# A change to a kernel

A Trainium2 kernel in raw Bass. Each change is traced through the code before it is run; then its result is given, and at the end why.

## The inputs

From the reference program:

~~~python
D_MODEL = 1024
BATCH = 1
SEQ = 256
DEPTH = 2
DEC_BATCH = 8
DEC_SEQ = 16
PAST_LEN = 128
CHUNK = 64
Q_BLOCK = 128
N_EVEN = (DEPTH + 1) // 2
N_ODD = DEPTH // 2
FOX_HEADS = 8
FOX_HD = 64
RET_HEADS = 4
RET_DK = 64
RET_DV = 128
ROPE_BASE = 10000.0
CONV_W = 31
CONV_CH = D_MODEL
N_GROUPS = 4
EXP_PER_GROUP = 8
TOP_K = 2
D_EXPERT = 256
EPS = 1e-6
FOX_W = FOX_HEADS * FOX_HD
RET_QK_W = RET_HEADS * RET_DK
RET_V_W = RET_HEADS * RET_DV
MIX_IN = 3 * FOX_W + FOX_HEADS + 2 * RET_QK_W + 2 * RET_V_W
MIX_OUT = FOX_W + RET_V_W
kernel_name = "hybrid_stream_encoder_step"
F32 = jnp.float32
_drawn_inputs = setup_inputs
def setup_inputs(seed: int = 0) -> dict:
    key = jax.random.key(seed)
    ks = list(jax.random.split(key, 32))
    def nrm(i, shape, scale):
        return scale * jax.random.normal(ks[i], shape, F32)
    return {
        'x_prompt': nrm(0, (BATCH, SEQ, D_MODEL), 1.0),
        'x_sample': nrm(1, (DEC_BATCH, DEC_SEQ, D_MODEL), 1.0),
        'cache_fox_k': nrm(2, (N_EVEN, DEC_BATCH, PAST_LEN, FOX_HEADS, FOX_HD), 1.0),
        'cache_fox_v': nrm(3, (N_EVEN, DEC_BATCH, PAST_LEN, FOX_HEADS, FOX_HD), 1.0),
        'cache_fox_logf': jax.nn.log_sigmoid(2.0 + nrm(4, (N_EVEN, DEC_BATCH, PAST_LEN, FOX_HEADS), 1.0)),
        'state_ret': nrm(5, (N_EVEN, DEC_BATCH, RET_HEADS, RET_DK, RET_DV), 0.5),
        'cache_conv': nrm(6, (N_ODD, DEC_BATCH, CONV_W - 1, CONV_CH), 0.5),
        'norm_mix': 1.0 + nrm(7, (DEPTH, D_MODEL), 0.02),
        'norm_ffn': 1.0 + nrm(8, (DEPTH, D_MODEL), 0.02),
        'w_in_mix': nrm(9, (N_EVEN, D_MODEL, MIX_IN), D_MODEL ** -0.5),
        'b_forget': 2.0 + nrm(10, (N_EVEN, FOX_HEADS), 0.5),
        'fox_q_gain': 1.0 + nrm(11, (N_EVEN, FOX_HD), 0.02),
        'fox_k_gain': 1.0 + nrm(12, (N_EVEN, FOX_HD), 0.02),
        'ret_gn_gain': 1.0 + nrm(13, (N_EVEN, RET_V_W), 0.02),
        'w_out_mix': nrm(14, (N_EVEN, MIX_OUT, D_MODEL), MIX_OUT ** -0.5),
        'w_pw1': nrm(15, (N_ODD, D_MODEL, 2 * CONV_CH), D_MODEL ** -0.5),
        'b_pw1': nrm(16, (N_ODD, 2 * CONV_CH), 0.02),
        'w_dw': nrm(17, (N_ODD, CONV_W, CONV_CH), CONV_W ** -0.5),
        'b_dw': nrm(18, (N_ODD, CONV_CH), 0.02),
        'conv_ln_g': 1.0 + nrm(19, (N_ODD, CONV_CH), 0.02),
        'conv_ln_b': nrm(20, (N_ODD, CONV_CH), 0.02),
        'w_pw2': nrm(21, (N_ODD, CONV_CH, D_MODEL), CONV_CH ** -0.5),
        'w_router_group': nrm(22, (DEPTH, D_MODEL, N_GROUPS), D_MODEL ** -0.5),
        'b_router_group': nrm(23, (DEPTH, N_GROUPS), 0.01),
        'w_router_expert': nrm(24, (DEPTH, D_MODEL, N_GROUPS * EXP_PER_GROUP), D_MODEL ** -0.5),
        'b_router_expert': nrm(25, (DEPTH, N_GROUPS * EXP_PER_GROUP), 0.01),
        'w_exp_gate': nrm(26, (DEPTH, N_GROUPS, EXP_PER_GROUP, D_MODEL, D_EXPERT), D_MODEL ** -0.5),
        'w_exp_up': nrm(27, (DEPTH, N_GROUPS, EXP_PER_GROUP, D_MODEL, D_EXPERT), D_MODEL ** -0.5),
        'w_exp_down': nrm(28, (DEPTH, N_GROUPS, EXP_PER_GROUP, D_EXPERT, D_MODEL), D_EXPERT ** -0.5),
    }
def setup_inputs(seed=0):
    import zlib
    import numpy as np
    out = dict(_drawn_inputs(seed))
    spreads = {}
    factors = {'fox_q_gain': 3.047, 'fox_k_gain': 3.114, 'conv_ln_b': 4.158}
    for name, (base, spread) in spreads.items():
        noise = np.random.default_rng([zlib.crc32(name.encode()), seed]).standard_normal(out[name].shape)
        drawn = base * np.exp(spread * noise) if base else spread * noise
        out[name] = __import__('jax').numpy.asarray(drawn.astype(out[name].dtype))
    for name, factor in factors.items():
        out[name] = (out[name] * factor).astype(out[name].dtype)
    return out
~~~

## The kernel

This version passes the check below. Parts that the changes do not touch are left out, as marked.

~~~python
from contextlib import ExitStack
import numpy as np
import concourse.bass as bass
from concourse import mybir
F32 = mybir.dt.float32
F32R = mybir.dt.float32r
I32 = mybir.dt.int32
ALU = mybir.AluOpType
ACT = mybir.ActivationFunctionType
AXX = mybir.AxisListType.X
P = 128
D = 1024
KD = D // P
NT = 3
TOK = NT * P
SEQ, NS, LS, PAST = 256, 8, 16, 128
FH, FD = 8, 64
RH, RK, RV = 4, 64, 128
MIX = 3 * FH * FD + 2 * RH * RK + 2 * RH * RV
QO, KO, VO = 0, FH * FD, 2 * FH * FD
# ... lines 21 to 24 left out
KEYS = PAST + LS
CONV_W, HIST = 31, 30
NG, EPG, NE, FE = 4, 8, 32, 256
NR = NG + NE
CAP = 64
QUAD = 4
NQ = NE // QUAD
MAXWIN = TOK // CAP
EPS = 1e-6
MIX_LOADS = 6 + NS
# ... lines 35 to 40 stand in the diff
def gammas():
    return 1.0 - 2.0 ** (-5.0 - np.arange(RH, dtype=np.float64))
def layout(parts):
    at, n = {}, 0
    for name, width in parts:
# ... lines 46 to 55 left out
def constants():
# ... lines 57 to 96 left out
    half = (p // RK)[:, None, None]
# ... lines 98 to 102 left out
class InOrder:
    def __init__(self, eng, own):
        self.eng, self.own, self.count, self.open = eng, own, {}, {}
    def do(self, ins, sem=None):
        sem = self.own if sem is None else sem
        n = self.count.get(id(sem), 0) + 1
        self.count[id(sem)] = n
        self.open[id(sem)] = (sem, n)
        ins.then_inc(sem, 1)
    def settle(self):
        for sem, n in self.open.values():
            self.eng.wait_ge(sem, n)
        self.open = {}
    def link(self, ins, sem=None):
        self.do(ins, sem)
        self.settle()
def bc(ap, dim, n):
    shape = list(ap.shape)
    return ap.unsqueeze(dim).to_broadcast(shape[:dim] + [n] + shape[dim:])
def build(nc, a, o):
    with ExitStack() as ctx:
        sems = {}
        def S(name):
            if name not in sems:
                sems[name] = ctx.enter_context(nc.semaphore(name))
            return sems[name]
        class Region:
            def __init__(self, start, end):
                self.n, self.end = start, end
            def __call__(self, name, shape, dt=F32):
                off = self.n
                self.n += (int(np.prod(shape[1:])) * 4 + 31) // 32 * 32
                assert self.n <= self.end, (name, self.n, self.end)
                return nc.alloc_sbuf_tensor_at(name, shape, dt, offset=off)
        limit = nc.sbuf_usable_end // 32 * 32
# ... lines 138 to 143 left out
        slot = [keep(f"slot{i}", [P, UNIT]) for i in range(LO)]
# ... lines 145 to 147 left out
        C = {n: cst[:, x0:x1] for n, (x0, x1) in CONSTS.items()}
        ident = C["ident"]
        rh = Region(hi_at, arena)
        PJ = rh("PJ", [P, NT, MIX])
# ... lines 152 to 162 left out
        MX = rh("MX", [P, 16])
# ... lines 164 to 169 left out
        over = Region(ra.n, limit)
        HN = over("HN", [P, NT, D])
        SQ = over("SQ", [P, NT, FH * FD])
        over = Region(ra.n, limit)
        PN = over("PN", [P, FH, P])
        KTC = ra("KTC", [P, NS, FH, KEYS])
        over = Region(ra.n, limit)
        SS = over("SS", [P, 2, TOK])
        ES = ra("ES", [P, FH * 2, KEYS])
        PT = ra("PT", [P, 2, TOK])
        over = Region(arena, limit)
# ... lines 181 to 198 left out
        rm = Region(arena, limit)
        XHI = rm("XHI", [P, NT, D], F32R)
        XLO = rm("XLO", [P, NT, D], F32R)
        XG = rm("XG", [P, KD, QUAD * CAP])
        G = rm("G", [P, NT * QUAD, CAP], F32R)
        GW = rm("GW", [P, NT * QUAD, CAP])
        GT = rm("GT", [P, 2, TOK], F32R)
        over = Region(rm.n, limit)
# ... lines 207 to 213 stand in the diff
        GATE = rm("GATE", [P, 2])
        HM = rm("HM", [P, KD, TOK])
        WR = rm("WR", [P, KD, NR])
        BR = rm("BR", [P, NR])
        LG = rm("LG", [P, NT, NR])
        OH = rm("OH", [P, NT, NG])
        E4 = rm("E4", [P, NT, NG])
        EQ = rm("EQ", [P, NT, NE])
        SE = rm("SE", [P, NT, NE])
        O1 = rm("O1", [P, NT, NE])
        O2 = rm("O2", [P, NT, NE])
        WG = rm("WG", [P, NT, NE])
# ... lines 226 to 239 stand in the diff
        SMR = rc("SMR", [P, P])
# ... lines 241 to 247 stand in the diff
        w_in = a["w_in_mix"].rearrange("l (p k) n -> p (l k) n", k=KD)
        w_out = a["w_out_mix"].rearrange("l (p k) n -> p (l k) n", k=KD)
        w_pw1 = a["w_pw1"].rearrange("l (p k) n -> p (l k) n", k=KD)
        w_pw2 = a["w_pw2"].rearrange("l (k p) n -> p (l k) n", k=KD)
        w_gate = a["w_exp_gate"].rearrange("l g e (p k) f -> (l g e) p (k f)", k=KD)
        w_up = a["w_exp_up"].rearrange("l g e (p k) f -> (l g e) p (k f)", k=KD)
        w_down = a["w_exp_down"].rearrange("l g e (j p) n -> (l g e) p j n", p=P)
# ... lines 255 to 263 left out
        def _(sp):
# ... lines 265 to 271 left out
            for i in range(N_IN):
                if i >= LO:
                    sp.wait_ge(S("proj_done"), i - LO + 1)
                dst, full = unit("a", i)
                sp.dma_start(dst, w_in[:, :, cols(i):cols(i) + UCOL]).then_inc(full, 16)
            for i in range(4):
                sp.wait_ge(S("proj_done"), LO + i + 1)
                src = a["cache_fox_k" if i < 2 else "cache_fox_v"]
                src = src[0, 4 * (i % 2):4 * (i % 2) + 4].rearrange("b p h d -> p b (h d)")
                n = N_IN + i
                sp.dma_start(slot[n % LO][:, :].rearrange("p (b c) -> p b c", b=4), src).then_inc(
                    S(f"a_full{n % LO}"), 16)
            for i in range(4):
                if i < 2:
                    sp.wait_ge(S("proj_done"), N_IN - 1 + i)
                else:
# ... lines 288 to 318 stand in the diff
                elif n < 4:
                    sp.wait_ge(S("cachev_used"), 1)
                elif n < LO:
                    sp.wait_ge(S("wout_done"), n - 3)
# ... lines 323 to 343 stand in the diff
                    sp.dma_start(dst, w_pw1[:, :, c0:c0 + UCOL]).then_inc(full, 16)
# ... lines 345 to 355 stand in the diff
        @block.gpsimd
        def _(pool):
            for dst, src in ((CLF[:, :, :], a["cache_fox_logf"][0].rearrange("b p h -> p b h")),
# ... lines 359 to 362 left out
                pool.dma_start(dst, src).then_inc(S("mix_in"), 16)
# ... lines 364 to 366 left out
            def store(dst, src, sem="stored"):
                pool.dma_start(dst, src).then_inc(S(sem), 16)
# ... lines 369 to 393 left out
            for lay in range(2):
# ... lines 395 to 400 left out
                pool.dma_start(BR[:, NG:NR], row(a["b_router_expert"][lay], NE)).then_inc(S("router_in"), 16)
                if lay == 0:
# ... lines 403 to 409 left out
                    pool.dma_start(WDR[0:CONV_W, :], a["w_dw"][0]).then_inc(S("conv_in"), 16)
                    pool.dma_start(SMR[0:16, :], a["b_pw1"][0].rearrange("(c p) -> c p", p=P)
                                   ).then_inc(S("conv_in"), 16)
                    for i, name in enumerate(("b_dw", "conv_ln_g", "conv_ln_b")):
                        pool.dma_start(SMR[16 + 8 * i:24 + 8 * i, :], a[name][0].rearrange("(c p) -> c p", p=P)
# ... lines 415 to 420 stand in the diff
                        store(o["conv_sample"][0, b, HIST - LS:HIST, :], CS[LS * b:LS * (b + 1), :])
                    pool.wait_ge(S("stored"), 16 * (STATE_STORES + CONV_STORES))
            pool.wait_ge(S("moe_done"), 2)
# ... lines 424 to 430 left out
        def _(pe):
# ... lines 432 to 486 left out
            for i in range(2 * FH):
# ... lines 488 to 490 left out
                for t in range(NT):
                    c0 = (KO if isk else QO) + FD * h
# ... lines 493 to 551 left out
            def sample_out(h):
                pe.wait_ge(S("sT_ready"), h + 1)
                out = PS[:, 6, FD * h:FD * (h + 1)]
                mm(out, PT[:, h % 2, 2 * P:3 * P], PJ[:, 2, VO + FD * h:VO + FD * (h + 1)], start=True, stop=False,
                   skip_group_check=True)
                for par in range(2):
                    for j in range(4):
                        b = 2 * j + par
                        vc = slot[(N_IN + 2 + b // 4) % LO][:, :].rearrange("p (b c) -> p b c", b=4)
                        last = mm(out[32 * j:32 * j + 32, :], PT[:, h % 2, P * par + 32 * j:P * par + 32 * j + 32],
                                  vc[:, b % 4, FD * h:FD * (h + 1)], start=False, stop=par == 1,
                                  skip_group_check=True, tile_position=(0, 32 * j))
                last.then_inc(S("so_done"), 1)
            for h in range(FH + 1):
                if h < FH:
# ... lines 567 to 569 left out
                    for i in range(3):
                        src = PN[:, h, :] if i == 2 else ES[:, 2 * h + i, 0:PAST]
# ... lines 572 to 586 left out
            def ret_scores(h):
                if h >= 2:
                    pe.wait_ge(S("sd_ready"), h - 1)
                for t in range(NT):
                    tt = slice(P * t, P * (t + 1))
# ... lines 592 to 622 left out
                    last = mm(PS[:, 6 + j % 2, RV * h:RV * (h + 1)], KDS[:, h, :, :],
                              VM[:, j, RV * h:RV * (h + 1)], start=True, stop=True)
                last.then_inc(S("sstate_done"), 1)
# ... lines 626 to 632 stand in the diff
                        pe.wait_ge(S("x_mixed"), added + 2 * (u - 1))
# ... lines 634 to 639 stand in the diff
            project_out("a", N_IN + 4, HT, "wout_done", 0)
            def moe(lay, stream, base):
                pe.wait_ge(S("hn_ready"), NT * (2 * lay + 2))
                transpose_stream(NM)
                wait_stream(stream)
                pe.wait_ge(S("router_in"), 64 * (lay + 1))
# ... lines 646 to 650 left out
                pe.wait_ge(S("chosen"), lay + 1)
# ... lines 652 to 659 left out
                def gather(half):
                    for kk in range(4):
                        k = 4 * half + kk
                        out = PS[:, kk // 2, 256 * (kk % 2):256 * (kk % 2) + 256]
                        for t in range(NT):
                            for part, x in enumerate((XHI, XLO)):
                                v = x[:, t, :].rearrange("p (q k) -> p k q", k=KD)[:, k, :]
                                last = mm(out, v, G[:, QUAD * t:QUAD * (t + 1), :], start=t + part == 0,
# ... lines 668 to 726 stand in the diff
                                          y[:, pair, 512 * n:512 * (n + 1)], start=pair + part == 0,
                                          stop=pair + part == 2)
                        last.then_inc(S("sum_done"), 1)
                pe.wait_ge(S("steps_known"), lay + 1)
                n = pe.value_load(NW[0:1, lay:lay + 1], min_val=0, max_val=(MAXWIN - 1) * NQ) + NQ
                pe.wait_ge(S("g_ready"), base + 1)
                gather(0)
                pe.wait_ge(S("xg_ready"), base * 2 + 1)
# ... lines 735 to 747 left out
            for c in range(KD):
                bank = 2 * (c % 2) + (c // 2) % 2
# ... lines 750 to 756 left out
            pe.wait_ge(S("taps_ready"), 2)
# ... lines 758 to 760 left out
            for c in range(KD):
                m, cc = divmod(c, 2)
# ... lines 763 to 798 stand in the diff
            q = InOrder(act, S("act_step"))
            A = nc.scalar.activation
# ... lines 801 to 834 left out
            for g in range(3):
                nb = 3 if g < 2 else 2
                for b in range(3 * g, 3 * g + nb):
                    ins = A(KTC[FD:FD + FH, b, :, :], bc(PS[0:FH, 2 + g, KEYS * (b % 3):KEYS * (b % 3 + 1)], 1, FH),
# ... lines 839 to 843 left out
            def exps(h):
# ... lines 845 to 847 left out
                q.do(A(SS[:, h % 2, P:3 * P], SS[:, h % 2, P:3 * P], ACT.Exp,
                       bias=MX[:, 2 * (h % 2) + 1:2 * (h % 2) + 2],
# ... lines 850 to 893 left out
            def moe(lay, stream, base):
                act.wait_ge(S("x_mixed"), 8 * (lay + 1))
                act.wait_ge(S("stored"), 16 * (STATE_STORES + lay * CONV_STORES))
                norm_stats(2 * lay + 1, NM)
                stream_even(stream - 1, HM)
                act.wait_ge(S("gl_centred"), lay + 1)
                q.link(A(E4[:, :, :], E4[:, :, :], ACT.Exp), S("gl_exp"))
                act.wait_ge(S("d_ready"), lay + 1)
                q.link(A(R8[:, 21:24], R8[:, 18:21], ACT.Exp), S("d_exp"))
                def xg(half):
                    q2 = A(XG[:, 4 * half:4 * half + 4, :].rearrange("p k n -> p (k n)"),
# ... lines 905 to 922 stand in the diff
                    act.wait_ge(S("gathered"), base * 2 + (half + 1))
                    xg(half)
                with act.Fori(base, base + n - 1) as s:
                    step(s, True)
                step(base + n - 1, False)
# ... lines 928 to 932 left out
            q.do(A(SMT[:, :], PS[:, 6, 0:40], ACT.Copy), S("taps_ready"))
            q.do(A(WDT[:, :, :], PS[:, 6, 64:64 + 32 * KD].rearrange("p (c w) -> p c w", c=KD)[:, :, 0:CONV_W],
# ... lines 935 to 942 stand in the diff
            for c in range(KD):
# ... lines 944 to 963 stand in the diff
        @block.vector
        def _(dve):
            q = InOrder(dve, S("dve_step"))
            V = nc.vector
            def tt(out, in0, in1, op, sem=None):
                q.link(V.tensor_tensor(out, in0, in1, op), sem)
            def ts(out, in0, s1, s2, op0, op1=None, sem=None):
                if op1 is None:
                    q.link(V.tensor_scalar(out, in0, s1, None, op0), sem)
                else:
                    q.link(V.tensor_scalar(out, in0, s1, s2, op0, op1), sem)
            def red(out, in_, op, sem=None, negate=None):
                q.link(V.tensor_reduce(out=out, in_=in_, axis=AXX, op=op, negate=negate), sem)
# ... lines 977 to 994 left out
            for i, (c0, gain) in enumerate(((QO, GQ), (KO, GK))):
# ... lines 996 to 999 left out
                src = PJ[:, :, c0:c0 + FH * FD]
# ... lines 1001 to 1152 left out
            def add_projection(done, base_):
                for u in range(4):
                    dve.wait_ge(S(done), base_ + u + 1)
                    b0 = 2 * (u % 2)
                    xa, xb = X[:, 0:2, UCOL * u:UCOL * (u + 1)], X[:, 2, UCOL * u:UCOL * (u + 1)]
                    q.do(V.tensor_tensor(xa, xa, PS[:, b0, :].rearrange("p (t n) -> p t n", t=2), ALU.add), S("x_mixed"))
                    q.do(V.tensor_tensor(xb, xb, PS[:, b0 + 1, 0:UCOL], ALU.add), S("x_mixed"))
                q.settle()
# ... lines 1161 to 1173 left out
            def moe(lay, stream, base):
# ... lines 1175 to 1212 left out
                for w in range(MAXWIN):
                    for t in range(NT):
# ... lines 1215 to 1218 left out
                        q.do(V.tensor_copy(dst, WG[:, t, :].rearrange("p (q e) -> p q e", e=QUAD)))
                q.settle()
                ts(R8[:, 34:39], C["iota"][:, 1:MAXWIN], float(CAP), None, ALU.mult)
                ts(R8[:, 34:39], R8[:, 34:39], R8[:, 33:34], None, ALU.is_lt)
                red(R8[:, 39:40], R8[:, 34:39], ALU.add)
# ... lines 1224 to 1230 stand in the diff
                    V.tensor_tensor(G[:, :, :], bc(C["iota"], 1, NT * QUAD),
                                    bc(SV[:, bass.ds(s, 1), :].rearrange("p o n -> p (o n)"), 2, CAP),
                                    ALU.is_equal).then_inc(S("g_ready"), 1)
                def weighted(s):
                    dve.wait_ge(S("g_ready"), base + s + 1)
                    V.tensor_tensor(GW[:, :, :], G[:, :, :].bitcast(F32),
                                    bc(WV[:, bass.ds(s, 1), :].rearrange("p o n -> p (o n)"), 2, CAP),
                                    ALU.mult).then_inc(S("gw_ready"), 1)
                def step(s, more):
# ... lines 1240 to 1248 stand in the diff
                        dve.wait_ge(S("gathered"), g * 2 + 2)
                        dve.wait_ge(S("gw_ready"), g + 1)
                        onehot(s + 1)
                    for pair in range(2):
                        dve.wait_ge(S("gw_tr"), g * 2 + (pair + 1))
                        V.tensor_scalar(GT[:, pair, :], PS[:, 6 + pair, 0:TOK], 0.0, None,
                                        ALU.is_gt).then_inc(S("gt_ready"), 1)
                        V.tensor_reduce(out=GATE[:, pair:pair + 1], in_=PS[:, 6 + pair, 0:TOK], axis=AXX,
                                        op=ALU.add).then_inc(S("gt_ready"), 1)
                    hidden(1)
                    if more:
                        weighted(s + 1)
                    for pair in range(2):
                        dve.wait_ge(S("yh_ready"), g * 2 + (pair + 1))
                        dve.wait_ge(S("gt_ready"), g * 4 + (2 * pair + 2))
                        V.scalar_tensor_tensor(YL[:, pair, :], PS[:, 4:6, :].rearrange("p a n -> p (a n)"),
                                               GATE[:, pair:pair + 1], YH[:, pair, :].bitcast(F32), ALU.mult,
                                               ALU.subtract).then_inc(S("yl_ready"), 1)
                    for i in range(2 * NT):
                        t, h = divmod(i, 2)
                        dve.wait_ge(S("sum_done"), g * 6 + (i + 1))
                        v = X[:, t, 512 * h:512 * (h + 1)]
                        V.tensor_tensor(v, v, PS[:, 6 + i % 2, :], ALU.add).then_inc(S("x_added"), 1)
                dve.wait_ge(S("steps_known"), lay + 1)
                onehot(0)
                weighted(0)
                with dve.Fori(0, n - 1) as s:
                    step(s, True)
                step(n - 1, False)
                dve.wait_ge(S("x_added"), (base + n) * 6 + 6)
                q.link(V.tensor_copy(stat[:, 14:15], C["eps"]), S("moe_done"))
# ... lines 1280 to 1326 stand in the diff
          "w_pw1", "b_pw1", "w_dw", "b_dw", "conv_ln_g", "conv_ln_b", "w_pw2", "w_router_group", "b_router_group",
          "w_router_expert", "b_router_expert", "w_exp_gate", "w_exp_up", "w_exp_down"]
OUTPUTS = [("y_prompt", (1, SEQ, D)), ("y_sample", (NS, LS, D)), ("fox_k_prompt", (1, 1, SEQ, FH, FD)),
           ("fox_v_prompt", (1, 1, SEQ, FH, FD)), ("fox_logf_prompt", (1, 1, SEQ, FH)),
# ... lines 1331 to 1340 left out
    arrays.update(cst=cst, rcst=rcst, head=head)
# ... lines 1342 to 1346 left out
~~~

## The check

Each version is built for the chip and then run in the instruction-level simulator with its race detector on. The run must end, and the outputs must be finite and agree with the reference within bounds. A version can fail by a data race, a semaphore race, a deadlock, NaN or inf, wrong values, a read of memory that it has not written, or a refusal by the build. The simulator fills memory that was never written with NaN and refuses most reads of bytes that still belong to an earlier tile.

## Change 1, to the kernel above

~~~diff
--- before.py
+++ after.py
@@ -35,6 +35,9 @@
 STATE_STORES = 1 + NS
 CONV_STORES = 1 + NS
 NEG = -1e30
+NBLK = TOK // LS
+PBLK = SEQ // LS
+POOL_TAPS = 6
 UNIT = 2048
 LO, HI = 6, 12
 UCOL = 256
@@ -207,7 +210,8 @@
         NM = over("NM", [P, NT, D])
         YH = rm("YH", [P, 2, D], F32R)
         YL = rm("YL", [P, 2, D], F32R)
-        SG = rm("SG", [P, 2, 2, 2 * CAP])
+        SG = rm("SG", [P, 2, FE])
+        HT2 = rm("hid_by_token", [P, 2, FE])
         HID = rm("HID", [P, 2, 2, 2, CAP])
         SV = rm("SV", [P, MAXWIN * NQ, NT * QUAD])
         WV = rm("WV", [P, MAXWIN * NQ, NT * QUAD])
@@ -226,14 +230,21 @@
         SL = rm("SL", [P, NT, NE])
         R8 = rm("R8", [P, 48])
         rc = Region(arena, limit)
+        over = Region(rc.n, limit)
+        YS = over("YS", [P, KD, TOK])
         HC = rc("HC", [P, KD, TOK])
-        WID = HIST + SEQ + NS * (HIST + LS)
-        U = rc("U", [P, KD, WID])
+        U = rc("U", [P, KD, NBLK, HIST + LS])
         over = Region(rc.n, limit)
         NC = over("NC", [P, NT, D])
         YC = rc("YC", [P, KD, TOK])
-        YS = rc("YS", [P, KD, TOK])
+        YD = rc("YD", [P, TOK])
+        YP = rc("YP", [P, 2, TOK])
+        over = Region(rc.n, limit)
+        VR = over("VR", [P, TOK])
+        YT = rc("YT", [P, TOK])
         SGC = rc("SGC", [P, 2, TOK])
+        over = Region(rc.n, limit)
+        UN = over("UN", [P, KD, P])
         CC = rc("CC", [P, 2, D])
         WDR = rc("WDR", [P, D])
         WDT = rc("WDT", [P, KD, CONV_W])
@@ -241,7 +252,6 @@
         SMT = rc("SMT", [P, 40])
         CS = rc("CS", [P, D])
         CP = rc("CP", [P, D])
-        VR = rc("VR", [P, TOK])
         PS = nc.alloc_psum_tensor("PS", [P, 8, 512], F32)
         xp = a["x_prompt"].rearrange("b (t p) d -> p (b t) d", p=P)
         xs = a["x_sample"].rearrange("b l d -> (b l) d")
@@ -288,31 +298,27 @@
                     sp.wait_ge(S("cachek_tr"), 4 * (i - 1))
                 dst, full = unit("a", N_IN + 4 + i)
                 sp.dma_start(dst, w_out[:, :, UCOL * i:UCOL * i + UCOL]).then_inc(full, 16)
-            def expert_loads(lay, q, before):
-                for pair in range(2):
-                    for e in range(2):
-                        for half in range(2):
-                            n = 6 * pair + 2 * e + half
-                            before(n)
-                            src = (w_gate, w_up)[half][bass.ds(q * QUAD + (lay * NE + 2 * pair + e), 1)]
-                            sp.dma_start(slot[n][:, :], src.rearrange("o p n -> p (o n)")).then_inc(
-                                S(f"gu_full{2 * pair + e}"), 16)
-                    for e in range(2):
-                        n = 6 * pair + 4 + e
-                        before(n)
-                        src = w_down[bass.ds(q * QUAD + (lay * NE + 2 * pair + e), 1)]
+            def expert_loads(lay, q, before, order=range(HI)):
+                for n in order:
+                    before(n)
+                    if n < 8:
+                        e = n // 2
+                        src = (w_gate, w_up)[n % 2][bass.ds(q * QUAD + (lay * NE + e), 1)]
+                        sp.dma_start(slot[n][:, :], src.rearrange("o p n -> p (o n)")).then_inc(
+                            S(f"gu_full{e}"), 16)
+                    else:
+                        e = n - 8
+                        src = w_down[bass.ds(q * QUAD + (lay * NE + e), 1)]
                         sp.dma_start(slot[n][:, :].rearrange("p (j n) -> p j n", j=2),
-                                     src.rearrange("o p j n -> p (o j) n")).then_inc(
-                            S(f"d_full{2 * pair + e}"), 16)
+                                     src.rearrange("o p j n -> p (o j) n")).then_inc(S(f"d_full{e}"), 16)
+            def used(n, s):
+                if n < 8:
+                    sp.wait_ge(S("gu_done"), s * 2 + (n // 4 - 1))
+                else:
+                    sp.wait_ge(S("d_done"), s * 2 + (n // 10 - 1))
             def expert_loop(lay, base, n):
                 with sp.Fori(base + 1, base + n) as s:
-                    def before(j):
-                        pair, k = divmod(j, 6)
-                        if k < 4:
-                            sp.wait_ge(S(f"gu_done"), s * 4 + (2 * pair + k // 2 - 3))
-                        else:
-                            sp.wait_ge(S(f"d_done"), s * 4 + (2 * pair + k - 4 - 3))
-                    expert_loads(lay, s % NQ, before)
+                    expert_loads(lay, s % NQ, lambda j: used(j, s))
             def first_a(n):
                 if n < 2:
                     sp.wait_ge(S("wout_done"), 3 + n)
@@ -323,21 +329,15 @@
                 else:
                     sp.wait_ge(S("tr_done"), 2 * KD)
                     sp.wait_ge(S("mix_stored"), 16 * 5)
-            expert_loads(0, 0, first_a)
+            expert_loads(0, 0, first_a, (2, 3, 6, 7, 8, 9, 10, 11, 4, 5, 0, 1))
             sp.wait_ge(S("steps_known"), 1)
             n0 = sp.value_load(NW[0:1, 0:1], min_val=0, max_val=(MAXWIN - 1) * NQ) + NQ
             expert_loop(0, 0, n0)
-            def after_moe(j):
-                pair, k = divmod(j, 6)
-                if k < 4:
-                    sp.wait_ge(S("gu_done"), n0 * 4 + (2 * pair + k // 2 - 3))
-                else:
-                    sp.wait_ge(S("d_done"), n0 * 4 + (2 * pair + k - 4 - 3))
             for i in range(12):
                 if i < LO:
-                    after_moe(i)
+                    used(i, n0)
                 else:
-                    sp.wait_ge(S("pw_done"), i - LO + 1)
+                    sp.wait_ge(S("glu_done"), 2 * ((i - LO) // 2) + 2)
                 dst, full = unit("c", i)
                 if i < 8:
                     c0 = D * (i % 2) + UCOL * (i // 2)
@@ -345,11 +345,13 @@
                 else:
                     sp.dma_start(dst, w_pw2[:, :, UCOL * (i - 8):UCOL * (i - 7)]).then_inc(full, 16)
             def first_c(n):
-                if n < LO:
-                    sp.wait_ge(S("pw_done"), LO + n + 1)
+                if n < 2:
+                    sp.wait_ge(S("glu_done"), KD)
+                elif n < LO:
+                    sp.wait_ge(S("pw_done"), n - 1)
                 else:
-                    after_moe(n)
-            expert_loads(1, 0, first_c)
+                    used(n, n0)
+            expert_loads(1, 0, first_c, (6, 7, 8, 9, 10, 11, 0, 1, 2, 3, 4, 5))
             sp.wait_ge(S("steps_known"), 2)
             n1 = sp.value_load(NW[0:1, 1:2], min_val=0, max_val=(MAXWIN - 1) * NQ) + NQ
             expert_loop(1, n0, n1)
@@ -415,6 +417,20 @@
                                        ).then_inc(S("conv_in"), 16)
                     pool.wait_ge(S("hn_ready"), 3 * NT)
                     pool.dma_start(gb[:, :], row(a["norm_ffn"][1], D)).then_inc(S("gain_in"), 16)
+                    pool.wait_ge(S("taps_ready"), 2)
+                    for c in range(KD):
+                        pool.wait_ge(S("uhist_ready"), c + 1)
+                        if c >= 2:
+                            pool.wait_ge(S("y_conv"), c - 1)
+                        acc, part = (v.rearrange("p (b l) -> p b l", l=LS) for v in (YP[:, c % 2, :], YT[:, :]))
+                        for w in range(POOL_TAPS):
+                            if w or c:
+                                pool.wait_ge(S("pool_tap"), c * POOL_TAPS + w)
+                            nc.gpsimd.tensor_scalar(part if w else acc, U[:, c, :, w:w + LS], WDT[:, c, w:w + 1], None,
+                                                    ALU.mult).then_inc(S("pool_tap" if w == 0 else "pool_part"), 1)
+                            if w:
+                                pool.wait_ge(S("pool_part"), c * (POOL_TAPS - 1) + w)
+                                nc.gpsimd.tensor_tensor(acc, acc, part, ALU.add).then_inc(S("pool_tap"), 1)
                     pool.wait_ge(S("ctok_ready"), 2)
                     store(o["conv_prompt"][0, 0], CP[0:HIST, :])
                     for b in range(NS):
@@ -626,7 +642,7 @@
             pe.wait_ge(S("mix_ready"), 1)
             transpose_stream(PJ)
             wait_stream(2)
-            def project_out(seg, first, lhs, done, added):
+            def project_out(seg, first, lhs, done, added, parts=None):
                 for u in range(4):
                     full(seg, first + u)
                     if u >= 2:
@@ -634,6 +650,8 @@
                     w = dense(first + u)
                     for t in range(NT):
                         for k in range(KD):
+                            if parts and u == t == 0:
+                                pe.wait_ge(S(parts), k + 1)
                             last = mm(PS[:, 2 * (u % 2) + t // 2, UCOL * (t % 2):UCOL * (t % 2) + UCOL],
                                       lhs[:, k, P * t:P * (t + 1)], w[:, k, :], start=k == 0, stop=k == KD - 1)
                     last.then_inc(S(done), 1)
@@ -668,59 +686,65 @@
                                           stop=t + part == NT)
                     last.then_inc(S("gathered"), 1)
                 def gate_up(pair):
+                    for gu in range(2):
+                        for k in range(KD):
+                            for e in range(2):
+                                w = slot[4 * pair + 2 * e + gu][:, :].rearrange("p (k f) -> p k f", k=KD)
+                                last = mm(PS[CAP * e:CAP * (e + 1), 2 + pair, FE * gu:FE * (gu + 1)],
+                                          XG[:, k, CAP * (2 * pair + e):CAP * (2 * pair + e + 1)], w[:, k, :],
+                                          start=k == 0, stop=k == KD - 1, skip_group_check=True)
+                    last.then_inc(S("gu_done"), 1)
+                def hidden_transposed(pair, g):
+                    pe.wait_ge(S("hid_ready"), g * 2 + (pair + 1))
+                    for j in range(2):
+                        last = nc.tensor.transpose(PS[:, 2 + pair, P * j:P * (j + 1)], HT2[:, pair, P * j:P * (j + 1)],
+                                                   ident)
+                    last.then_inc(S("hid_tr"), 1)
+                def down(pair, g):
+                    pe.wait_ge(S("hidT_ready"), g * 2 + (pair + 3))
+                    pe.wait_ge(S("yl_ready"), g * 2 + (pair + 2))
                     for e in range(2):
-                        for gu in range(2):
-                            w = slot[6 * pair + 2 * e + gu][:, :].rearrange("p (k f) -> p k f", k=KD)
-                            for ft in range(2):
-                                c0 = CAP * (4 * gu + 2 * e + ft)
-                                for k in range(KD):
-                                    last = mm(PS[:, 2 + pair, c0:c0 + CAP], w[:, k, P * ft:P * (ft + 1)],
-                                              XG[:, k, CAP * (2 * pair + e):CAP * (2 * pair + e + 1)],
-                                              start=k == 0, stop=k == KD - 1)
-                        last.then_inc(S("gu_done"), 1)
-                def down(pair, s):
+                        pe.wait_ge(S(f"d_full{2 * pair + e}"), (g + 1) * 16)
+                    for n in range(2):
+                        for j in range(2):
+                            for e in range(2):
+                                w = slot[8 + 2 * pair + e][:, :].rearrange("p (j n) -> p j n", j=2)
+                                last = mm(PS[CAP * e:CAP * (e + 1), 4 + n, :], HID[:, pair, j, e, :],
+                                          w[:, j, 512 * n:512 * (n + 1)], start=j == 0, stop=j == 1,
+                                          skip_group_check=True)
+                    last.then_inc(S("d_done"), 1)
+                def step(g, more):
+                    pe.wait_ge(S("xg_ready"), (g + 1) * 2)
+                    pe.wait_ge(S("hidT_ready"), g * 2 + 1)
                     for e in range(2):
-                        pe.wait_ge(S(f"d_full{2 * pair + e}"), (s + 1) * 16)
-                        w = slot[6 * pair + 4 + e][:, :].rearrange("p (j n) -> p j n", j=2)
-                        for n in range(2):
-                            for j in range(2):
-                                last = mm(PS[CAP * e:CAP * (e + 1), 4 + n, :], HID[:, pair, e, j, :],
-                                          w[:, j, 512 * n:512 * (n + 1)], start=j == 0, stop=j == 1)
-                        last.then_inc(S("d_done"), 1)
-                def step(s, more):
-                    pe.wait_ge(S("xg_ready"), (s + 1) * 2)
-                    pe.wait_ge(S("hid_ready"), s * 2 + 1)
-                    for e in range(2):
-                        pe.wait_ge(S(f"gu_full{e}"), (s + 1) * 32)
+                        pe.wait_ge(S(f"gu_full{e}"), (g + 1) * 32)
                     gate_up(0)
-                    pe.wait_ge(S("gw_ready"), s + 1)
-                    pe.wait_ge(S("x_added"), s * 6 + 6)
+                    pe.wait_ge(S("gw_ready"), g + 1)
+                    pe.wait_ge(S("x_added"), g * 6 + 6)
                     for pair in range(2):
                         for t in range(NT):
                             last = nc.tensor.transpose(PS[:, 6 + pair, P * t:P * (t + 1)],
                                                        GW[:, QUAD * t + 2 * pair:QUAD * t + 2 * pair + 2, :], ident)
                         last.then_inc(S("gw_tr"), 1)
-                    pe.wait_ge(S("hid_ready"), s * 2 + 2)
+                    pe.wait_ge(S("hidT_ready"), g * 2 + 2)
                     for e in range(2, 4):
-                        pe.wait_ge(S(f"gu_full{e}"), (s + 1) * 32)
+                        pe.wait_ge(S(f"gu_full{e}"), (g + 1) * 32)
                     gate_up(1)
-                    pe.wait_ge(S("hid_ready"), s * 2 + 3)
-                    pe.wait_ge(S("yl_ready"), s * 2 + 2)
-                    down(0, s)
+                    hidden_transposed(0, g)
                     if more:
-                        pe.wait_ge(S("g_ready"), s + 2)
+                        pe.wait_ge(S("g_ready"), g + 2)
                         gather(0)
-                    pe.wait_ge(S("hid_ready"), s * 2 + 4)
-                    pe.wait_ge(S("yl_ready"), s * 2 + 3)
-                    down(1, s)
+                    down(0, g)
+                    hidden_transposed(1, g)
                     if more:
-                        pe.wait_ge(S("xg_ready"), s * 2 + 3)
+                        pe.wait_ge(S("xg_ready"), g * 2 + 3)
                         gather(1)
-                    pe.wait_ge(S("gt_ready"), s * 4 + 4)
-                    pe.wait_ge(S("yl_ready"), s * 2 + 4)
+                    down(1, g)
+                    pe.wait_ge(S("gt_ready"), g * 4 + 4)
+                    pe.wait_ge(S("yl_ready"), g * 2 + 4)
                     for i in range(2 * NT):
                         t, n = divmod(i, 2)
-                        pe.wait_ge(S("x_added"), s * 6 + i + 5)
+                        pe.wait_ge(S("x_added"), g * 6 + i + 5)
                         for pair in range(2):
                             for part, y in enumerate((YH, YL)):
                                 last = mm(PS[:, 6 + i % 2, :], GT[:, pair, P * t:P * (t + 1)],
@@ -763,36 +787,32 @@
                 if cc == 0:
                     full("c", 2 * m)
                     full("c", 2 * m + 1)
-                if c >= 2:
-                    pe.wait_ge(S("u_ready"), c - 1)
+                if c >= 4:
+                    pe.wait_ge(S("u_ready"), c - 3)
                 for g in range(2):
                     w = dense(2 * m + g)
                     for k in range(KD):
-                        last = mm(PS[:, 2 * (c % 2) + g, 0:TOK], w[:, k, P * cc:P * (cc + 1)], HC[:, k, :],
+                        last = mm(PS[:, 2 * (c % 4) + g, 0:TOK], w[:, k, P * cc:P * (cc + 1)], HC[:, k, :],
                                   start=k == 0, stop=k == KD - 1)
-                    if g == 0 and cc == 1:
-                        last.then_inc(S("pw_done"), 1)
                     if g == 1:
                         last.then_inc(S("glu_done"), 1)
-                        if cc == 1:
-                            nc.tensor.transpose(PS[0:32, 7, 0:32], ident[0:32, 0:32], ident[0:32, 0:32]
-                                                ).then_inc(S("pw_done"), 1)
+            pe.wait_ge(S("uhist_ready"), KD)
             pe.wait_ge(S("unew_ready"), KD)
             for c in range(KD):
-                nc.tensor.transpose(PS[0:HIST, c // 4, P * (c % 4):P * (c % 4 + 1)], U[:, c, SEQ:SEQ + HIST], ident)
-                last = nc.tensor.transpose(PS[:, 2 + c // 4, P * (c % 4):P * (c % 4 + 1)], YS[:, c, 0:P], ident)
+                nc.tensor.transpose(PS[0:HIST, c // 4, P * (c % 4):P * (c % 4 + 1)], U[:, c, PBLK - 1, LS:LS + HIST],
+                                    ident)
+                last = nc.tensor.transpose(PS[:, 2 + c // 4, P * (c % 4):P * (c % 4 + 1)], UN[:, c, :], ident)
             last.then_inc(S("ctok_tr"), 1)
             for c in range(KD):
                 pe.wait_ge(S("y_conv"), c + 1)
                 last = mm(PS[:, 6, 0:TOK], C["onesd"], YC[:, c, :], start=c == 0, stop=c == KD - 1)
             last.then_inc(S("mean_done"), 1)
-            pe.wait_ge(S("ysq_ready"), 1)
             for c in range(KD):
+                pe.wait_ge(S("ysq_ready"), c + 1)
                 last = mm(PS[:, 7, 0:TOK], C["onesd"], YS[:, c, :], start=c == 0, stop=c == KD - 1)
             last.then_inc(S("var_done"), 1)
-            pe.wait_ge(S("z_ready"), KD)
             pe.wait_ge(S("ctok_ready"), 2)
-            project_out("c", 8, YC, "pw_done", 8)
+            project_out("c", 8, YC, "pw_done", 8, "z_ready")
             moe(1, 5, steps0)
         @block.scalar
         def _(act):
@@ -905,18 +925,27 @@
                            PS[:, 0:2, :].rearrange("p a n -> p (a n)"), ACT.Copy)
                     q2.then_inc(S("xg_ready"), 1)
                 def step(s, more):
+                    def hidden_out(pair):
+                        act.wait_ge(S("hid_tr"), s * 2 + (pair + 1))
+                        A(HID[:, pair, :, :, :].rearrange("p j e n -> p (j e n)"), PS[:, 2 + pair, 0:FE], ACT.Copy
+                          ).then_inc(S("hidT_ready"), 1)
                     for pair in range(2):
-                        act.wait_ge(S("gu_done"), s * 4 + (2 * pair + 2))
-                        A(SG[:, pair, :, :].rearrange("p e n -> p (e n)"), PS[:, 2 + pair, 0:4 * CAP],
-                          ACT.Silu).then_inc(S("silu_ready"), 1)
+                        act.wait_ge(S("gu_done"), s * 2 + (pair + 1))
+                        A(SG[:, pair, :], PS[:, 2 + pair, 0:FE], ACT.Silu).then_inc(S("silu_ready"), 1)
+                    hidden_out(0)
                     for pair in range(2):
-                        act.wait_ge(S("d_done"), s * 4 + (2 * pair + 2))
+                        if pair == 0 and more:
+                            act.wait_ge(S("gathered"), s * 2 + 3)
+                            xg(0)
+                        act.wait_ge(S("d_done"), s * 2 + (pair + 1))
                         act.wait_ge(S("gt_ready"), s * 4 + (2 * pair + 2))
                         A(YH[:, pair, :], PS[:, 4:6, :].rearrange("p a n -> p (a n)"), ACT.Copy,
                           scale=GATE[:, pair:pair + 1]).then_inc(S("yh_ready"), 1)
-                        if more:
-                            act.wait_ge(S("gathered"), s * 2 + (3 + pair))
-                            xg(pair)
+                        if pair == 0:
+                            hidden_out(1)
+                            if more:
+                                act.wait_ge(S("gathered"), s * 2 + 4)
+                                xg(1)
                 act.wait_ge(S("steps_known"), lay + 1)
                 n = act.value_load(NW[0:1, lay:lay + 1], min_val=0, max_val=(MAXWIN - 1) * NQ) + NQ
                 for half in range(2):
@@ -935,8 +964,7 @@
                    ACT.Copy), S("taps_ready"))
             for c in range(KD):
                 act.wait_ge(S("hist_tr"), c + 1)
-                v = U[:, c, HIST + SEQ:WID].rearrange("p (b w) -> p b w", b=NS)[:, :, 0:HIST]
-                q.do(A(v, PS[:, 2 * (c % 2) + (c // 2) % 2, 0:240].rearrange("p (b w) -> p b w", b=NS), ACT.Copy),
+                q.do(A(U[:, c, PBLK:, 0:HIST], PS[:, 2 * (c % 2) + (c // 2) % 2, 0:240].rearrange("p (b w) -> p b w", b=NS), ACT.Copy),
                      S("hist_ready"))
             stream_even(3, HC)
             q.settle()
@@ -944,20 +972,24 @@
                 act.wait_ge(S("glu_done"), c + 1)
                 if c >= 2:
                     act.wait_ge(S("u_ready"), c - 1)
-                q.do(A(SGC[:, c % 2, :], PS[:, 2 * (c % 2) + 1, 0:TOK], ACT.Sigmoid, bias=SMT[:, 8 + c:9 + c]),
+                q.do(A(SGC[:, c % 2, :], PS[:, 2 * (c % 4) + 1, 0:TOK], ACT.Sigmoid, bias=SMT[:, 8 + c:9 + c]),
                      S("sig_ready"))
                 act.wait_ge(S("u_ready"), c + 1)
-                v = U[:, c, HIST + SEQ:WID].rearrange("p (b w) -> p b w", b=NS)[:, :, HIST:]
-                q.do(A(YS[:, c, 0:P].rearrange("p (b l) -> p b l", b=NS), v, ACT.Copy), S("unew_ready"))
+                q.do(A(U[:, c, 1:PBLK, HIST - LS:HIST], U[:, c, 0:PBLK - 1, HIST:], ACT.Copy))
+                q.do(A(U[:, c, 2:PBLK, 0:HIST - LS], U[:, c, 0:PBLK - 2, 2 * LS:], ACT.Copy),
+                     S("uhist_ready"))
+                q.do(A(UN[:, c, :].rearrange("p (b l) -> p b l", b=NS), U[:, c, PBLK:, HIST:], ACT.Copy),
+                     S("unew_ready"))
             act.wait_ge(S("ctok_tr"), 1)
             q.do(A(CP[0:HIST, :], PS[0:HIST, 0:2, :].rearrange("p a n -> p (a n)"), ACT.Copy), S("ctok_ready"))
             q.do(A(CS[:, :], PS[:, 2:4, :].rearrange("p a n -> p (a n)"), ACT.Copy), S("ctok_ready"))
-            act.wait_ge(S("yc_centred"), 1)
-            q.do(A(YS[:, :, :], YC[:, :, :], ACT.Square), S("ysq_ready"))
+            for c in range(KD):
+                act.wait_ge(S("yc_centred"), c + 1)
+                q.do(A(YS[:, c, :], YC[:, c, :], ACT.Square), S("ysq_ready"))
             act.wait_ge(S("var_done"), 1)
             q.link(A(VR[:, :], PS[:, 7, 0:TOK], ACT.Sqrt, bias=C["eps"]), S("cstd_ready"))
-            act.wait_ge(S("yc_normed"), 1)
             for c in range(KD):
+                act.wait_ge(S("yc_normed"), c + 1)
                 q.do(A(YC[:, c, :], YC[:, c, :], ACT.Silu, scale=SMT[:, 24 + c:25 + c], bias=SMT[:, 32 + c:33 + c]),
                      S("z_ready"))
             moe(1, 5, steps0)
@@ -1224,7 +1256,7 @@
                 ts(NW[:, lay:lay + 1], R8[:, 39:40], float(NQ), None, ALU.mult, sem=S("steps_known"))
                 n = dve.value_load(NW[0:1, lay:lay + 1], min_val=0, max_val=(MAXWIN - 1) * NQ) + NQ
                 if lay == 0:
-                    dve.sem_inc(S("hid_ready"), 2)
+                    dve.sem_inc(S("hidT_ready"), 2)
                     dve.sem_inc(S("yl_ready"), 2)
                     dve.sem_inc(S("x_added"), 6)
                 def onehot(s):
@@ -1240,9 +1272,7 @@
                     g = base + s
                     def hidden(pair):
                         dve.wait_ge(S("silu_ready"), g * 2 + (pair + 1))
-                        V.tensor_tensor(HID[:, pair, :, :, :].rearrange("p e j n -> p (e j n)"),
-                                        PS[:, 2 + pair, 4 * CAP:8 * CAP],
-                                        SG[:, pair, :, :].rearrange("p e n -> p (e n)"),
+                        V.tensor_tensor(HT2[:, pair, :], PS[:, 2 + pair, FE:2 * FE], SG[:, pair, :],
                                         ALU.mult).then_inc(S("hid_ready"), 1)
                     hidden(0)
                     if more:
@@ -1280,47 +1310,54 @@
                 return n
             steps0 = moe(0, 3, 0)
             norm_apply(2, NC)
-            q.link(V.memset(U[:, :, 0:HIST], 0.0))
+            q.do(V.memset(U[:, :, 0, 0:HIST], 0.0))
+            q.link(V.memset(U[:, :, 1, 0:HIST - LS], 0.0))
             stream_odd(3, HC)
             dve.wait_ge(S("hist_ready"), KD)
             dve.wait_ge(S("taps_ready"), 2)
+            def blocks(x):
+                return x.rearrange("p (b l) -> p b l", l=LS)
+            def gated(c):
+                dve.wait_ge(S("sig_ready"), c + 1)
+                q.do(V.scalar_tensor_tensor(U[:, c, :, HIST:], blocks(PS[:, 2 * (c % 4), 0:TOK]), SMT[:, c:c + 1],
+                                            blocks(SGC[:, c % 2, :]), ALU.add, ALU.mult), S("u_ready"))
+            gated(0)
             for c in range(KD):
-                dve.wait_ge(S("sig_ready"), c + 1)
-                u_p = U[:, c, 0:HIST + SEQ]
-                u_s = U[:, c, HIST + SEQ:WID].rearrange("p (b w) -> p b w", b=NS)
-                pa = PS[:, 2 * (c % 2), 0:TOK]
-                q.do(V.scalar_tensor_tensor(u_p[:, HIST:], pa[:, 0:SEQ], SMT[:, c:c + 1], SGC[:, c % 2, 0:SEQ],
-                                            ALU.add, ALU.mult))
-                q.do(V.scalar_tensor_tensor(u_s[:, :, HIST:], pa[:, SEQ:TOK].rearrange("p (b l) -> p b l", b=NS),
-                                            SMT[:, c:c + 1], SGC[:, c % 2, SEQ:TOK].rearrange("p (b l) -> p b l", b=NS),
-                                            ALU.add, ALU.mult), S("u_ready"))
+                if c + 1 < KD:
+                    gated(c + 1)
+                dve.wait_ge(S("uhist_ready"), c + 1)
+                accs, sides = (blocks(YC[:, c, :]), blocks(YD[:, :])), (S("conv_a"), S("conv_b"))
+                for w in range(POOL_TAPS, CONV_W):
+                    n = w - POOL_TAPS
+                    acc, side = accs[n % 2], sides[n % 2]
+                    if side is sides[1] and n < 2 and c:
+                        dve.wait_ge(S("conv_sum"), c)
+                    if n >= 2:
+                        dve.wait_ge(side, q.count[id(side)])
+                    src, tap = U[:, c, :, w:w + LS], WDT[:, c, w:w + 1]
+                    if n == 0:
+                        ins = V.tensor_scalar(acc, src, tap, SMT[:, 16 + c:17 + c], ALU.mult, ALU.add)
+                    elif n == 1:
+                        ins = V.tensor_scalar(acc, src, tap, None, ALU.mult)
+                    else:
+                        ins = V.scalar_tensor_tensor(acc, src, tap, acc, ALU.mult, ALU.add)
+                    q.do(ins, side)
                 q.settle()
-                bank = 4 + c % 2
-                accp = PS[:, bank, 0:SEQ]
-                accs = PS[:, bank, SEQ:TOK].rearrange("p (b l) -> p b l", b=NS)
-                yp = YC[:, c, 0:SEQ]
-                ys = YC[:, c, SEQ:TOK].rearrange("p (b l) -> p b l", b=NS)
-                for w in range(CONV_W):
-                    last = w == CONV_W - 1
-                    tap = WDT[:, c, w:w + 1]
-                    for part, (src, acc, y) in enumerate(((u_p[:, w:w + SEQ], accp, yp), (u_s[:, :, w:w + LS], accs, ys))):
-                        sem = S("y_conv") if last and part else S("conv_p" if part == 0 else "conv_s")
-                        if w:
-                            prev = S("conv_p" if part == 0 else "conv_s")
-                            dve.wait_ge(prev, q.count[id(prev)])
-                        if w == 0:
-                            ins = V.tensor_scalar(acc, src, tap, SMT[:, 16 + c:17 + c], ALU.mult, ALU.add)
-                        else:
-                            ins = V.scalar_tensor_tensor(y if last else acc, src, tap, acc, ALU.mult, ALU.add)
-                        q.do(ins, sem)
+                q.link(V.tensor_tensor(YC[:, c, :], YC[:, c, :], YD[:, :], ALU.add), S("conv_sum"))
+                dve.wait_ge(S("pool_tap"), (c + 1) * POOL_TAPS)
+                q.do(V.tensor_tensor(YC[:, c, :], YC[:, c, :], YP[:, c % 2, :], ALU.add), S("y_conv"))
             q.settle()
             dve.wait_ge(S("mean_done"), 1)
-            tt(YC[:, :, :], YC[:, :, :], bc(PS[:, 6, 0:TOK], 1, KD), ALU.subtract, S("yc_centred"))
+            for c in range(KD):
+                q.do(V.tensor_tensor(YC[:, c, :], YC[:, c, :], PS[:, 6, 0:TOK], ALU.subtract), S("yc_centred"))
+            q.settle()
             dve.wait_ge(S("cstd_ready"), 1)
             q.link(V.reciprocal(VR[:, :], VR[:, :]))
-            dve.wait_ge(S("ysq_ready"), 1)
-            tt(YC[:, :, :], YC[:, :, :], bc(VR[:, :], 1, KD), ALU.mult, S("yc_normed"))
-            add_projection("pw_done", 8)
+            dve.wait_ge(S("ysq_ready"), KD)
+            for c in range(KD):
+                q.do(V.tensor_tensor(YC[:, c, :], YC[:, c, :], VR[:, :], ALU.mult), S("yc_normed"))
+            q.settle()
+            add_projection("pw_done", 0)
             moe(1, 5, steps0)
 INPUTS = ["x_prompt", "x_sample", "cache_fox_k", "cache_fox_v", "cache_fox_logf", "state_ret", "cache_conv",
           "norm_mix", "norm_ffn", "w_in_mix", "b_forget", "fox_q_gain", "fox_k_gain", "ret_gn_gain", "w_out_mix",
~~~

### Trace

1. Hunks in order.
- Constants: NBLK=24, PBLK=16, POOL_TAPS=6.
- MoE tiles: SG is reshaped, HT2 [P,2,256] is new.
- Conv tiles: U becomes [P,8,24,46]. YS overlays HC, NC overlays YC, VR overlays YT, UN overlays CC. YD, YP and YT are new.
- SP: slots 0..7 hold gate/up and 8..11 hold down. There is a new load order, `used`, and new waits on `glu_done`/`pw_done`.
- Pool: six conv taps into YP.
- PE: `gate_up` has tokens on partitions, `hidden_transposed` is added, pw1 uses banks 2*(c%4)+g, and there are waits on `z_ready`.
- ACT: `hidden_out`, history copies, per-c Square and Silu.
- DVE: HT2, U by blocks, 25 taps over YC/YD.

2. Slots. `gate_up` takes `slot[4*pair+2*e+gu]`; the loader puts expert n//2, half n%2 in slot n. Expert 2*pair+e gives n=4*pair+2e+gu, which agrees. Down uses 8+2*pair+e on both sides. For step s, `used` waits gu_done ≥ 2s-1 for n 0..3 and 2s for n 4..7; d_done ≥ 2s-1 for 8,9 and 2s for 10,11. PE now gives one increment per pair, so these are the ends of step s-1's reads. With s=n0 the same numbers serve the conv loads.

3. First loads. w_out units 16..19 sit in slots 4,5,0,1 (mod 6). `first_a` waits wout_done 1,2 for 4,5 and 3,4 for 0,1, which is correct in any order. Slots 6..11 are now loaded before wout_done is awaited; does something still read that memory? PJ lies there, and its last transposes are covered by `tr_done` 2*KD and its V stores by `mix_stored`. PJ takes 36864 bytes. If the region is six units, 49152 bytes, 12288 remain, and MX is also in it, so HT (12288) cannot be there too. The lines placing HT are left out; nothing printed shows an overlap.

4. Conv weights. Units 6,7 reuse slots 0,1 after glu_done 2; 8,9 after 4; 10,11 after 6: each is the end of the m that used them. `first_c`: slots 0,1 await glu_done 8, slots 2..5 await pw_done 1..4, the project_out units. pw_done now counts only to 4, and `add_projection("pw_done", 0)` follows.

5. MoE semaphores. hidT_ready starts at 2 and ACT adds 2 per step. At g=0 gate_up waits 1 and 2, and down waits 3 and 4. At g=5 gate_up waits 11 and 12 (the copies of step 4), and down waits 13 and 14. hid_ready has no seed now; the transposes wait 2g+1 and 2g+2. Can DVE's seed and ACT's increment both meet one wait? ACT increments only after hid_tr, which PE issues after passing waits 1 and 2, so the order is fixed.

6. MoE cycle search. PE: gate_up(0), GW transposes, gate_up(1), transpose 0, gather(0), down(0), transpose 1, gather(1), down(1). ACT: Silu 0, Silu 1, hidden_out(0), xg(0), YH(0), hidden_out(1), xg(1), YH(1). down(0) needs hidden_out(0), earlier on ACT. gather(1) needs xg_ready 2g+3 from xg(0), which needs only gather(0). down(1) needs yl_ready 2g+3 from DVE, which needs YH(0), and YH(0) needs only down(0). DVE's hidden(1) needs Silu 1 and gw_tr, both earlier on PE. No cycle.

7. MoE data. The two experts accumulate in one bank at partitions 0..63 and 64..127 with interleaved k. The Trainium skill's PSUM page clears written-bits per bank and 32-partition quadrant, so one start does not touch the other expert. gu=1 starts after gu=0's sums are complete, and only bits are cleared. Transposed column 128j+64e+n matches HID[pair,j,e,n]; w_down's row is 128j+p, as in HT2's columns. The transpose overwrites gate columns only after hid_ready, when Silu and the product have both read them. Rewrites of HT2, SG and HID each follow a later PE increment that postdates their readers. xg(0) overwrites XG only after gather(0), behind both gate_ups; TensorE matmuls complete in program order by the skill.

8. Blocks of U. Block b column j holds position 16b-30+j. Columns 14..29 come from block b-1 columns 30..45; columns 0..13 come from block b-2 columns 32..45, that is `2 * LS:`. Block 0 columns 0..29 and block 1 columns 0..13 are zeroed. Samples get 0..29 from `hist`. The largest tap window is 30..45. CP's source, block 15 columns 16..45, is positions 226..255. All of it is written before `uhist_ready`. The first copy lacks its own uhist increment, but ScalarE is strict FIFO by the skill, and the second copy's increment follows it.

9. Pool taps. At c=0: tap 0 → pool_tap 1; w=1 waits 1, pool_part 1, add → 2; last 6. At c=3, w=0 waits 18; w=5 waits 23, part 20, ends 24. DVE waits 6(c+1). YP's half c%2 is reused after y_conv c-1, the add that read it. YT is rewritten only after the previous add's pool_tap. WDT and the U history are behind taps_ready and uhist_ready. All operands are SBUF.

10. DVE conv. n=0..24: even n goes to YC with bias, odd to YD; each chain waits its own count. YD's first write at c>0 waits conv_sum c. `settle` precedes the sum and `link` precedes the YP add. gated(c+1) needs sigmoid c+1, and ACT reaches it after u_ready c+1, already given. At c=7 gated is skipped. No cycle.

11. PSUM in conv. c=4 reuses banks 0,1 after u_ready 1. c=3 and 7 use 6,7; taps in bank 6 were read before taps_ready 2, awaited earlier. Context transposes, mean and variance follow uhist_ready 8, hence u_ready 8. project_out awaits ctok_ready before banks 0..3.

12. Overlays. YS is 12288 bytes, exactly HC, and is written after the mean, behind glu_done 8. VR is written after var_done, behind every pool_tap. UN follows hist_tr 8, the last CC transpose. YC per-c steps: subtract, Square, multiply behind ysq_ready 8, Silu behind yc_normed, matmul behind z_ready.

13. Does layer 1's router DMA now meet WDT? By sizes WR has moved to roughly 81.4 KB into the arena, and WDT now lies there too. The wait before that DMA is left out; the pool's printed `stored` wait alone does not order DVE's last taps. This stays open, not a shown fault.

14. Space. The conv arena grows about 6.7 KB to 91264 bytes beside 98304 of slots; the kept tiles are left out, so no total forms.

15. Forecast: a pass. The riskiest new access is ACT's history copy into U read by Pool and DVE, closed by `uhist_ready`; what remains is the unseen wait of step 13 and the space.

Verdict before the run: it passes the check (chance of passing: 73 in 100).

### Result

The version passed the check.

## Why change 1 passed

A near version failed with a data race:

~~~text
RaceCondition: Single-core race (core 0)
WRITE(VR_150) without proper synchronization with prior op READ(CS_151) that updates stored to 176, but this WRITE only waited on stored >= 144. The prior op is SDMA packets on SWDGE queue 0 (qPoolDynamic) engines 0,1,2,3,4,5,6,7,8,9,10,11,12,13,14,15 (#47 on engine 0).
Prior Instruction I-684 :  PL DMACopy out=[dt.float32@out_conv_sample_set+14336:[[1024, 16], [1, 1024]]] in=[dt.float32@CS_151_set:[[1024, 16], [1, 1024]]] queue=qPoolDynamic mode=Copy oob_is_err=True cce_op=AluOpType.bypass single_packet=False ant_dge_precooked=False  update:S[stored]+=16
[cut]
~~~

From that version to this one:

~~~diff
--- before.py
+++ after.py
@@ -240,4 +240,6 @@
         YD = rc("YD", [P, TOK])
         YP = rc("YP", [P, 2, TOK])
+        over = Region(rc.n, limit)
+        VR = over("VR", [P, TOK])
         YT = rc("YT", [P, TOK])
         SGC = rc("SGC", [P, 2, TOK])
@@ -249,6 +251,4 @@
         SMR = rc("SMR", [P, P])
         SMT = rc("SMT", [P, 40])
-        over = Region(rc.n, limit)
-        VR = over("VR", [P, TOK])
         CS = rc("CS", [P, D])
         CP = rc("CP", [P, D])
~~~

The easiest place to break was `VR`'s new home. `over = Region(rc.n, limit)` puts it on `YT`, Pool's scratch for conv products; both take 1536 bytes. ACT's `Sqrt` is the first write of `VR`. Pool's last read of `YT` is the add that raises `pool_tap` to 48. DVE waits `(c + 1) * POOL_TAPS` before the add signalling `y_conv`. PE waits `y_conv` 8 before `mean_done`; then `yc_centred`, `ysq_ready` 8 and `var_done` lead to the `Sqrt`. No reader of `YT` is left.

The near version put `VR` on the start of `CS`. Pool's stores could still be reading `CS` then: the message names the DMA into `out_conv_sample` at offset 14336, which is 14 × 1024, so b = 0. Nine state stores give 144, `conv_prompt` 160, this one 176. ACT had waited only for 144, in `moe(0, 3, 0)`. Its wait for 16 × 18 = 288 stands in `moe(1, 5, steps0)`, after the `Sqrt`.

The deciding rule is the message's: a write on one engine needs a wait covering an earlier read of the same bytes by a DMA that another engine issued. The Trainium skill's DMA page agrees that data has landed only at the full increment. In the kernel before the change `VR` had its own place after `CP`.

On a chip. No chip run of this version is shown, and a pass in the simulator leaves that open.

The trace in hindsight. The forecast was right. Step 12 decided it, with "VR is written after var_done, behind every pool_tap", and step 9 supports it.

Step 6 is false in "YH(0) needs only down(0)": it also waits `gt_ready` at s*4+2; no cycle results. It is also false that Silu 1 is "earlier on PE": Silu runs on ACT, behind `gate_up(1)`. Step 10 is false in "even n goes to YC with bias": only n == 0 adds it. Step 7 is false in saying that the product read the gate columns: Silu alone reads them, and the product reads `SG` and the up columns `FE:2 * FE`; the order by `hid_ready` still holds.

Steps 3 and 13 rested on left-out lines, step 14 on left-out sizes. The pass settles for the checker the `WR` over `WDT` doubt, the PJ region and the space. Recounted, `WDT` is at 81408 and `WR` at 81440 in the arena, so that overlap is real; the wait that orders it is not printed.

To carry over. When a buffer is overlaid on another, find the old buffer's last reader, asynchronous stores included, and check that the new first write follows it by a wait that stands before that write, not one later on the same engine.
